# A change to a kernel

A Trainium2 kernel in raw Bass. Each change is traced through the code before it is run; then its result is given, and at the end why.

## The inputs

From the reference program:

~~~python
D_MODEL = 1024
BATCH = 1
SEQ = 256
DEPTH = 2
PLE_DIM = 256
D_FF = 2816
D_RNN = D_MODEL
RNN_BLOCKS = 16
RNN_BW = D_RNN // RNN_BLOCKS
CONV_W = 4
RG_C = 8.0
N_HEADS = 8
HEAD_DIM = 128
D_ATTN = N_HEADS * HEAD_DIM
Q_BLOCK = 128
N_IN = 2 * D_RNN + 3 * D_ATTN + N_HEADS + 2 * D_MODEL
EPS = 1e-6
GRID_W = 64
CTX_LEN = 256
CONV_WIDTH = 31
CONV_PAD = (CONV_WIDTH - 1) // 2
N_Q_HEADS = 16
N_KV_HEADS = 4
HEAD_DIM_2 = 64
WINDOW = 128
BLOCK = 128
ROPE_BASE = 10000.0
NORM_EPS = 1e-6
N_MOD = 9
N_CONV_LAYERS = (DEPTH + 1) // 2
N_ATTN_LAYERS = DEPTH // 2
Q_DIM = N_Q_HEADS * HEAD_DIM_2
KV_DIM = N_KV_HEADS * HEAD_DIM_2
_drawn_inputs = setup_inputs
def setup_inputs(seed=0):
    out = dict(first_inputs(seed))
    for name, value in second_inputs(seed + 1).items():
        if name != "x":
            out[name + "_2"] = value
    return out
def setup_inputs(seed=0):
    import zlib
    import numpy as np
    out = dict(_drawn_inputs(seed))
    spreads = {}
    factors = {'merge_b': 8.0,
     'rg_ba': 24.613,
     'rg_bx': 8.0,
     'q_norm': 5.802,
     'k_norm': 6.455,
     'ple_norm': 4.62,
     'ple_b_gate': 8.0,
     'conv_pw1_b_2': 8.0,
     'conv_dw_b_2': 5.441,
     'conv_ln_g_2': 2.688,
     'conv_ln_b_2': 7.131,
     'conv_pw2_b_2': 4.57,
     'attn_sink_2': 8.0}
    for name, (base, spread) in spreads.items():
        noise = np.random.default_rng([zlib.crc32(name.encode()), seed]).standard_normal(out[name].shape)
        drawn = base * np.exp(spread * noise) if base else spread * noise
        out[name] = __import__('jax').numpy.asarray(drawn.astype(out[name].dtype))
    for name, factor in factors.items():
        out[name] = (out[name] * factor).astype(out[name].dtype)
    return out
~~~

## The kernel

This version passes the check below. Parts that the changes do not touch are left out, as marked.

~~~python
import numpy as np
import concourse.bass as bass
from concourse import mybir
F32 = mybir.dt.float32
F32R = mybir.dt.float32r
ALU = mybir.AluOpType
ACT = mybir.ActivationFunctionType
AX_X = mybir.AxisListType.X
P = 128
T = 256
D = 1024
C = D // P
DEPTH = 2
# ... lines 14 to 33 left out
FFN_UNITS = 34
K_MIX, K_FFN2, K_PLE, K_LAYER = FFN_UNITS, FFN_UNITS + 40, 2 * FFN_UNITS + 40, 2 * FFN_UNITS + 48
K_SECOND = DEPTH * K_LAYER
K2_CONV, K2_PW2 = K_SECOND + FFN_UNITS, K_SECOND + FFN_UNITS + 8
K2_FFN2 = K2_PW2 + 4
K2_L1 = K2_FFN2 + FFN_UNITS
K2_KV = K2_L1 + FFN_UNITS
K2_Q, K2_WO, K2_FFN4 = K2_KV + 2, K2_KV + 6, K2_KV + 10
# ... lines 42 to 57 left out
BATCHES = batch_places()
PLACES = [k for places in BATCHES for k in places]
assert len(PLACES) == 2 * MOD_UNITS and PLACES == sorted(PLACES)
BATCH_AT = {places[0]: b for b, places in enumerate(BATCHES) if places[0] == places[-1]}
# ... lines 62 to 65 left out
SUM_AT = {places[-1]: b for b, places in SPREAD.items()}
P_TURN_AT, P_HIGH_AT, P_LOW_AT = ({l * K_LAYER + K_FFN2 + j: l for l in range(DEPTH)} for j in (26, 28, 29))
# ... lines 68 to 78 stand in the diff
RAW_OF_MOD = {i: r for r, (k, i) in enumerate(RING) if i is not None}
class Unit:
    def __init__(self, k):
        self.k = k
        self.par = k % 2
        self.raw = RAW_OF_UNIT.get(k, 0)
        self.slot = self.raw % 4
    def later(self, by):
# ... lines 87 to 94 stand in the diff
        for first in FFN_STARTS:
# ... lines 96 to 104 left out
    def lo_done(self, t):
        return 2 * self.k + t + 9
    def mm_done(self, t):
        return 2 * self.k + t + 9
    def banks_free(self):
        return self.k // 2 + 1
    def read_out(self):
        return self.k // 2 + 2
# ... lines 113 to 151 left out
    tok = np.arange(T)
    d = i % HD
    place = np.where((d // 32)[:, None] == 0, (tok // 64)[None, :], (tok % 64)[None, :]).astype(np.float32)
# ... lines 155 to 165 left out
def build(nc, A, out):
    off = [(nc.sbuf_base + 31) // 32 * 32]
    def sb(name, shape, dt=F32, at=None):
        size = 4 * int(np.prod(shape[1:]))
        where = off[0] if at is None else at
        if at is None:
            off[0] += (size + 31) // 32 * 32
        return nc.alloc_sbuf_tensor_at(name, shape, dt, offset=where)
# ... lines 174 to 179 stand in the diff
        hh_ctx_at = off[0] - 4 * C * T
        Hl = sb("Hl", [P, 2, C, T], F32R)
        hl_ctx_at = off[0] - 4 * C * T
        edges = sb("edges", [P, 7 * P], at=hl_ctx_at)
        fh_at = off[0]
        Fh = sb("Fh", [P, 2, C, T], F32R)
        fl_at = off[0]
        Fl = sb("Fl", [P, 2, C, T], F32R)
# ... lines 188 to 201 left out
        wh = sb("wh", [P, 2, C, 256], F32R)
        wl = sb("wl", [P, 2, C, 256], F32R)
# ... lines 204 to 212 left out
        Pp = sb("Pp", [P, 2, 512])
# ... lines 214 to 218 left out
        par = sb("par", [P, PAR_TILES, P])
# ... lines 220 to 261 left out
        ps = ctx.enter_context(nc.psum_tensor("ps", [P, 8, 512], F32))
        def sem(name):
            return ctx.enter_context(nc.semaphore(name))
        raw_full = [sem(f"raw_full{i}") for i in range(4)]
        hi_done, lo_done, mm_done = sem("hi_done"), sem("lo_done"), sem("mm_done")
        banks_free = [sem(f"banks_free{i}") for i in range(2)]
# ... lines 268 to 271 left out
        sqa_done, sqm_done = sem("sqa_done"), sem("sqm_done")
# ... lines 273 to 275 left out
        sq_done, ss_done, std_done, hp_done, hh_done, h_done = (
            sem(n) for n in ("sq_done", "ss_done", "std_done", "hp_done", "hh_done", "h_done"))
# ... lines 278 to 284 left out
        qk_sq, qk_ss, qk_std = sem("qk_sq"), sem("qk_ss"), sem("qk_std")
        f_mm, f_in, f_abs = sem("f_mm"), sem("f_in"), sem("f_abs")
        y_done, yh_done, ya_done = sem("y_done"), sem("yh_done"), sem("ya_done")
        wfh_done, wfs_there, low_there, rq_there, dneg_there, bc_done, qkn_done, s_done, nmax_done, exp_done, pn_done, tr_done, pt_done, pv_done, oh_done, \
            o_done = (sem(n) for n in ("wfh_done", "wfs_there", "low_there", "rq_there", "dneg_there", "bc_done", "qkn_done", "s_done", "nmax_done", "exp_done",
                                       "pn_done", "tr_done", "pt_done", "pv_done", "oh_done", "o_done"))
        r_done = sem("r_done")
# ... lines 292 to 298 stand in the diff
        shifted_in = [sem(f"shifted_in{i}") for i in range(2)]
        shifted_in_act = [sem(f"shifted_in_act{i}") for i in range(2)]
        cv_done, mu_mm, cen_done, csq_done, var_mm, mean_there, var_there, mb_done, cstd_done, z_done, zt_done, zp_done, zh_done, z_there = (
            sem(n) for n in ("cv_done", "mu_mm", "cen_done", "csq_done", "var_mm", "mean_there", "var_there", "mb_done", "cstd_done",
                             "z_done", "zt_done", "zp_done", "zh_done", "z_there"))
        rot_mm, rot_done, dup_mm, dup_done, sink_mm, sink_done = (
            sem(n) for n in ("rot_mm", "rot_done", "dup_mm", "dup_done", "sink_mm", "sink_done"))
# ... lines 306 to 318 left out
        def twice(ap):
# ... lines 320 to 325 stand in the diff
            return w[:, 0:kc_n, P * t:P * t + P]
        def sums_at(b):
            return sums_of[list(SPREAD).index(b) % 2]
        def squares_of(i, n, roomy=False, on_pe=False):
            if n == T:
                return Tt[:, i % 2 if on_pe else min(i, 1), :].rearrange("p (s t n) -> p s t n", s=1, t=2)
            if roomy and i in (1, 2):
                return Gb[:, 4 * (i - 1):4 * i, :].rearrange("p (s t) n -> p s t n", s=2)
            return (Pp if i == 0 else Tt)[:].rearrange("p s (t n) -> p s t n", t=2)
# ... lines 335 to 354 left out
        def _(sp):
# ... lines 356 to 382 left out
            def wait_for_slot(u):
# ... lines 384 to 386 left out
                if i is None:
                    sp.wait_ge(lo_done, Unit(k).lo_done(1))
                elif i in ADDED:
                    sp.wait_ge(mod_added, ADDED[i] + 1)
# ... lines 391 to 397 stand in the diff
                    rows = A["ada_w_2"][u.l].rearrange("(c p) n -> p c n", p=P)
# ... lines 399 to 409 left out
            def load_cols(u, w, col, kc=C, k0=0, before_member=None):
                rows = w.rearrange("(c p) n -> p c n", p=P)
                wait_for_slot(u)
                for h in (1, 0):
                    a, n = h * (kc // 2), kc // 2
                    sp.dma_start(raw[:, u.slot, a:a + n, :], rows[:, k0 + a:k0 + a + n, col:col + 256]) \
                        .then_inc(raw_full[u.slot], 16)
                load_members(u.k, before_member)
# ... lines 418 to 476 left out
            pw2 = A["conv_pw2_w_2"][0]
            def spread_taps(j):
                sp.wait_ge(u_done, j + 1)
                if j >= 2:
                    sp.wait_ge(dw_mm, j - 1)
                for g in range(2):
                    for r in range(QUAD):
                        sp.dma_start(shifted[32 * r:32 * r + 32, j % 2, g, :, :],
                                     upad[32 * g:32 * g + 32, j % 2, :, r:r + SHIFTED]).then_inc(shifted_in[j % 2], 16)
            for j in range(C):
                if j >= 6:
# ... lines 488 to 496 stand in the diff
            for i, j in enumerate((4, 5, 0, 1, 2, 3)):
                load_cols(Unit(K2_KV + i), A["attn_w_qkv_2"][0], 256 * j)
# ... lines 499 to 510 left out
        def _(pe):
            pe.sem_inc(mm_done, 8)
            pe.sem_inc(rg_mm, 1)
            pe.sem_inc(f_mm, 1)
            def keep_busy(b, n):
                for _ in range(n):
# ... lines 517 to 529 stand in the diff
                    for kc in range(kc_n):
# ... lines 531 to 549 left out
            def part(buf, n, s=0):
                if n == T:
                    return lambda kc: buf[:, s, kc, :]
                return lambda kc: buf[:, 0:2, kc, :]
            def h_ready(norm):
                return lambda kc: pe.wait_ge(h_done, norm * C + (kc + 1))
            def sum_rows(b, ap, n, start, stop):
                for g in range(4):
                    mm = nc.tensor.matmul(ps[32 * g:32 * g + 32, b, 0:n // 4], ones[:, 0:32], quarter(ap, g, n),
# ... lines 559 to 569 stand in the diff
            def sum_squares(norm, i):
                pe.wait_ge(sq_done, norm * 4 + (i + 1))
# ... lines 572 to 581 left out
            def modulation(b, ms):
                for m in ms:
                    u = ModUnit(b, m)
                    if m == 0:
                        if b == 0:
                            pe.wait_ge(c_there, 1)
                        else:
                            pe.wait_ge(mod_kept, b)
                    pe.wait_ge(raw_full[u.slot], u.raw_full())
                    for kc in range(C):
                        j = kc % 4
                        mm = nc.tensor.matmul(ps[32 * j:32 * j + 32, 5, 0:256],
                                              cs[:, kc, 2 * (BATCH - 1 - m):2 * (BATCH - 1 - m) + 32], raw[:, u.slot, kc, :],
                                              start=(m == 0 and kc < 4), stop=(m == BATCH - 1 and kc >= 4))
                    mm.then_inc(mod_mm, 1)
# ... lines 597 to 605 left out
            def turn_modulation(b):
                pe.wait_ge(mod_copied, b + 1)
                if b >= 1:
                    pe.wait_ge(mod_kept, b)
                for t in range(2):
                    mm = nc.tensor.matmul(ps[:, 5, T + 2 * BATCH * t:T + 2 * BATCH * (t + 1)],
                                          mod_rows[:, P * t:P * (t + 1)], co[:, CO_SUM:CO_SUM + 2 * BATCH],
                                          start=True, stop=True)
# ... lines 614 to 626 stand in the diff
                    mm = nc.tensor.transpose(ps[:, 7, i * P:(i + 1) * P], ptok[:, i % 2, (i // 2) * P:(i // 2 + 1) * P],
# ... lines 628 to 642 left out
            def ffn(k, fi, hn, n, after, next_stage=None, norm=None):
# ... lines 644 to 650 stand in the diff
                                linear(u, part(uh, n, 1), part(ul, n, 1), n, ready=u_ready(norm), together=False,
                                       between=norm_between(0, 12, 15))
                            else:
# ... lines 654 to 662 stand in the diff
                                pe.wait_ge(f_done, done + (kc + 1))
# ... lines 664 to 669 stand in the diff
                            turn_patch(P_TURN_AT[u.k])
# ... lines 671 to 877 left out
            keep_busy(6, 5)
            sums(9, False, 512)
# ... lines 880 to 886 stand in the diff
            def place_taps():
                for g in range(4):
                    for r in range(QUAD):
                        taps = par_taps[:, 0:8 * QUAD * QUADS].rearrange("p (q r c) -> p q r c", r=QUAD, c=C)[:, :, r, :]
                        mm = nc.tensor.matmul(ps[32 * r:32 * r + 32, 6, QUADS * C * g:QUADS * C * (g + 1)]
                                              .rearrange("p (q c) -> p q c", c=C),
                                              ident[:, 32 * g:32 * g + 32], taps, start=True, stop=True)
                mm.then_inc(taps4_mm, 1)
# ... lines 895 to 914 left out
            def moments(j):
                pe.wait_ge(cen_done if j < 2 else cv_done, j + 1)
                sum_rows(6, QK[:, :, j, :], 512, j == 0, j == C - 1)
# ... lines 918 to 926 stand in the diff
# ... lines 927 to 943 left out
            turn_modulation(BATCH_AT[K2_PW2])
# ... lines 945 to 952 stand in the diff
            pe.wait_ge(ro_in, 16)
            def rotate(i, src):
                ue = Unit(K2_KV if i == 0 else K2_Q + i - 1)
                pe.wait_ge(banks_free[ue.par], ue.read_out())
                if i >= 2:
                    pe.wait_ge(rot_done, i - 1)
                nc.tensor.matmul(two(ps[:, rot_bank(i), :]), ro[:, RO_ROT:RO_ROT + P], src, start=True, stop=True) \
# ... lines 960 to 980 stand in the diff
                    rotate(j, q_tiles(j - 1))
                linear(Unit(K2_Q + j), part(Hh, T), part(Hl, T), T, between={C: rotate_last} if j >= 1 else {})
# ... lines 983 to 1002 left out
            def turn_probs2(v):
                pe.wait_ge(pn2_done, v + 1)
                if v >= 1:
                    pe.wait_ge(pt2_done, v)
                for e in range(2):
                    for kb in range(4):
                        mm = nc.tensor.transpose(ps[:, 4 + e, kb * P:(kb + 1) * P], probs2[v % 2][e][:, kb * P:(kb + 1) * P],
                                                 ident)
                mm.then_inc(tr2_done, 1)
# ... lines 1012 to 1024 left out
            for back in (1, 2):
                ue = Unit(K2_WO - back)
                pe.wait_ge(banks_free[ue.par], ue.read_out())
            for i in range(-1, STEPS):
                if i + 1 < STEPS:
# ... lines 1030 to 1039 stand in the diff
                pe.wait_ge(e2_done, STEPS)
# ... lines 1041 to 1044 left out
                head_values2(STEPS - 1)
# ... lines 1046 to 1051 stand in the diff
                for b in range(2):
                    for i in range(4):
                        kc = 4 * b + i
                        pe.wait_ge(final_done, kc + 1)
                        mm = nc.tensor.transpose(ps[:, 2 * n + b, i * P:(i + 1) * P],
                                                 Xx[:, kc, n * P:(n + 1) * P], ident)
# ... lines 1058 to 1065 stand in the diff
                act.wait_ge(mm_done, u.split_free(t))
                n = u.depth()
                nc.scalar.activation(tile_of(wh[:, u.par], t, n), tile_of(raw[:, u.slot], t, n), ACT.Copy) \
                    .then_inc(hi_done, 1)
            def copy_modulation(b):
                act.wait_ge(mod_mm, BATCH * (b + 1))
                if b >= 1:
                    act.wait_ge(mod_turned, b)
                nc.scalar.activation(mod_rows, ps[:, 5, 0:T], ACT.Copy).then_inc(mod_copied, 1)
            def tanh_table():
                nc.scalar.activation(eps[:, 1:2], eps[:, 0:1], ACT.Tanh)
            def root_table():
                nc.scalar.activation(eps[:, 1:2], eps[:, 0:1], ACT.Sqrt)
# ... lines 1079 to 1081 left out
            def squares(norm_i, i, n, u=None, roomy=False):
                if i == 3:
                    root_table()
                if u is not None:
                    act.wait_ge(banks_free[u.par], u.read_out())
                on_pe = summed_on_pe(norm_i)
                if i >= 2 and on_pe:
                    act.wait_ge(sqm_done, 3 * norm_i + (i - 1))
                elif i >= 2 and not roomy:
                    act.wait_ge(sqa_done, 2 * (norm_i - 4 * DEPTH - 1) + (i - 1))
                dst = squares_of(i, n, roomy, on_pe)
# ... lines 1093 to 1098 stand in the diff
                    kc = 2 * i + t
# ... lines 1100 to 1111 left out
            def deferred_norm(norm_i):
# ... lines 1113 to 1117 left out
                nc.scalar.activation(inverse_root(norm_i), ps[:, 4, 0:T], ACT.Copy).then_inc(r_there, 1)
            def norm(norm_i, n, with_h=None, shift=None, after=None):
                batch = BATCH_AT[after] if after else None
                act.wait_ge(ss_done, norm_i + 1)
                nc.scalar.activation(Rr[:, 0:n // 4], ps[:, 4, 0:n // 4], ACT.Sqrt, bias=eps[:, 0:1], scale=1.0 / D) \
                    .then_inc(std_done, 1)
# ... lines 1124 to 1144 stand in the diff
                        if u.k == 4:
# ... lines 1146 to 1161 left out
                        elif kind == "G":
                            act.wait_ge(mm_done, u.mm_done(0))
# ... lines 1164 to 1170 stand in the diff
                        if kind == "G":
                            act.wait_ge(banks_free[u.par], u.read_out())
                            dst = Fh[:, 0, i, :] if n == T else Fh[:, 0:2, i, :]
                            src = Pp[:, u.par, 0:n] if n == T else two(Pp[:, u.par, :])
                            nc.scalar.activation(dst, src, ACT.Copy).then_inc(fh_done, 1)
# ... lines 1176 to 1190 left out
            for l in range(DEPTH):
# ... lines 1192 to 1322 left out
                for j in range(4):
# ... lines 1324 to 1334 left out
                    u = u.later(1)
# ... lines 1336 to 1347 stand in the diff
            act.wait_ge(turned_out, 8)
# ... lines 1349 to 1386 left out
            for kc in range(C):
# ... lines 1388 to 1390 left out
                nc.scalar.activation(two(Tt[:, kc % 2, :]), QK[:, :, kc, :], ACT.Tanh, scale=tiny[:, kc:kc + 1],
                                     bias=tiny[:, 8 + kc:9 + kc])
                nc.scalar.activation(two(scaled[:, kc % 4, :]), QK[:, :, kc, :], ACT.Identity,
                                     scale=par[:, 2, R_LNG + kc:R_LNG + kc + 1],
                                     bias=par[:, 2, R_LNB + kc:R_LNB + kc + 1]).then_inc(zt_done, 1)
# ... lines 1396 to 1407 stand in the diff
            norm(11, 512, 4, shift(0, 2), after=K2_FFN2)
# ... lines 1409 to 1460 left out
        def _(dve):
            dve.sem_inc(lo_done, 8)
            dve.sem_inc(banks_free[0], 1)
            dve.sem_inc(banks_free[1], 1)
# ... lines 1465 to 1472 stand in the diff
                V.tensor_tensor(tile_of(wl[:, u.par], t, n), tile_of(raw[:, u.slot], t, n),
                                tile_of(wh[:, u.par], t, n).bitcast(F32), ALU.subtract).then_inc(lo_done, 1)
# ... lines 1475 to 1497 left out
                    .then_inc(p_there, 1)
# ... lines 1499 to 1530 stand in the diff
                    stt(S1[:, i, :, s], MOD[:, l, (3 * i + 1) * C:(3 * i + 2) * C, s], 1.0, par[:, 2, r:r + C],
# ... lines 1532 to 1535 left out
            def keep_modulation(b):
# ... lines 1537 to 1567 left out
            def ffn(k, fi, n, after, gate=None, norm=None):
                for g, units in groups_of(k):
                    for j, (kind, i, u) in enumerate(units):
# ... lines 1571 to 1576 left out
                        if u.k in P_LOW_AT:
# ... lines 1578 to 1583 stand in the diff
                            keep_modulation(0)
                        adding = ADD_AT.get(u.k)
                        last = g == 2 and kind == "O"
# ... lines 1587 to 1622 left out
                        elif gate is None:
                            dve.wait_ge(mm_done, u.mm_done(1))
                            x = Xx[:, 2 * i:2 * i + 2, :]
                            stt(x, pair(u), 0.25, x, ALU.mult, ALU.add).then_inc(banks_free[u.par], 1)
                            if last and i == 3 and deferred(after):
                                unscaled_low(after, i - 1)
                                unscaled_low(after, i)
# ... lines 1630 to 1637 stand in the diff
                            if n == T:
                                o, p, h = Fl[:, 0, i, :], Pp[:, u.par, 0:n], Fh[:, 0, i, :]
# ... lines 1640 to 1651 stand in the diff
                dve.drain()
# ... lines 1653 to 1727 left out
            for l in range(DEPTH):
# ... lines 1729 to 1935 left out
                for j in range(4):
# ... lines 1937 to 1943 left out
                    dve.wait_ge(mm_done, u.mm_done(1))
# ... lines 1945 to 1947 left out
                    stt(x, two(Ss[:]), 0.5, x, ALU.mult, ALU.add).then_inc(banks_free[u.par], 1)
                    if l == 0 and j >= 1:
# ... lines 1950 to 1957 stand in the diff
                return lambda kc, s: G1[:, i, kc, s:s + 1]
            def shift(l, i):
                return lambda kc, s: MOD[:, l, (3 * i) * C + kc, s:s + 1]
# ... lines 1961 to 1967 left out
# ... lines 1968 to 1974 stand in the diff
            V.tensor_scalar(par[:, 4, 0:PAR_ROWS[4]], par[:, 4, 0:PAR_ROWS[4]], 0.5, None, ALU.mult)
# ... lines 1976 to 1982 stand in the diff
            def centre_first():
# ... lines 1984 to 2003 left out
# ... lines 2004 to 2009 stand in the diff
                    dve.wait_ge(shifted_in_act[j % 2], 8 * 16 * (j // 2))
                pb = upad[:, u.par]
                stt(pb[:, :, PAD:PAD + T], two(Tt[:, u.par, :]), 1.0, two(Ss[:]), ALU.add, ALU.mult).then_inc(u_done, 1)
# ... lines 2013 to 2017 left out
                for tap in range(QUAD * PE_QUADS[j], TAPS):
                    i = tap - QUAD * PE_QUADS[j]
                    w = par[:, 3 + tap // 16, (tap % 16) * 8 + j:(tap % 16) * 8 + j + 1]
                    acc, src = two(Pp[:, i % 2, :]), pb[:, :, tap:tap + T]
# ... lines 2022 to 2066 left out
            for kc in range(C):
# ... lines 2068 to 2075 left out
                    z_low(kc - 1)
# ... lines 2077 to 2098 stand in the diff
            def rotated(i, tiles):
# ... lines 2100 to 2107 left out
            dve.wait_ge(mm_done, u.mm_done(1))
            V.tensor_copy(kraw, ps[:, 2 * u.par:2 * u.par + 2, :]).then_inc(banks_free[u.par], 1)
# ... lines 2110 to 2112 left out
            dve.wait_ge(mm_done, u.mm_done(1))
# ... lines 2114 to 2119 stand in the diff
                lo(u.later(2), 0)
                if j >= 1:
                    rotated(j, Qb[:, 2 * (j - 1):2 * j, :])
                else:
                    dve.wait_ge(mm_done, Unit(K2_Q).mm_done(0))
# ... lines 2125 to 2166 left out
            for j in range(4):
                u = Unit(K2_WO + j)
# ... lines 2169 to 2178 stand in the diff
                stt(Xx[:, kc, :], Xx[:, kc, :], par[:, 2, R_FING + kc:R_FING + kc + 1], ps[:, 4, 0:T], ALU.mult, ALU.mult) \
# ... lines 2180 to 2197 left out
~~~

## The check

Each version is built for the chip and then run in the instruction-level simulator with its race detector on. The run must end, and the outputs must be finite and agree with the reference within bounds. A version can fail by a data race, a semaphore race, a deadlock, NaN or inf, wrong values, a read of memory that it has not written, or a refusal by the build. The simulator fills memory that was never written with NaN and refuses most reads of bytes that still belong to an earlier tile.

## Change 1, to the kernel above

~~~diff
--- before.py
+++ after.py
@@ -68,11 +68,13 @@
 COPY_AT = {places[-1] + 1: b for b, places in SPREAD.items()}
 TURN_AT = {places[-1] + 2: b for b, places in SPREAD.items()}
 KEEP_AT = {places[-1] + 3: b for b, places in SPREAD.items()}
+LOADED_AFTER = [k + (b in BATCH_AT.values() and m > 0) for b, places in enumerate(BATCHES) for m, k in enumerate(places)]
+assert LOADED_AFTER == sorted(LOADED_AFTER)
 def ring_order():
     out = []
     for k in range(K2_END):
         out.append((k, None))
-        out += [(None, i) for i, place in enumerate(PLACES) if place == k]
+        out += [(None, i) for i, place in enumerate(LOADED_AFTER) if place == k]
     return out
 RING = ring_order()
 RAW_OF_UNIT = {k: r for r, (k, i) in enumerate(RING) if i is None}
@@ -87,8 +89,6 @@
         return Unit(self.k + by)
     def last(self):
         return self.k >= K2_END
-    def held(self):
-        return self.k - 1 in BATCH_AT
     def depth(self):
         if self.k < K_SECOND and self.k % K_LAYER >= K_PLE:
             return C if (self.k % K_LAYER - K_PLE) % 2 == 0 else PLE // P
@@ -174,6 +174,7 @@
     from contextlib import ExitStack
     ctx = ExitStack()
     with ctx:
+        XX = sb("XX", [P, 2, C, T], at=off[0])
         Xx = sb("Xx", [P, C, T])
         Xc = sb("Xc", [P, C, T])
         Hh = sb("Hh", [P, 2, C, T], F32R)
@@ -292,7 +293,7 @@
         mp_done, mh_done, m_done = sem("mp_done"), sem("mh_done"), sem("m_done")
         p_in, p_turned, pth_done, p_there = (
             sem(n) for n in ("p_in", "p_turned", "pth_done", "p_there"))
-        mod_added = sem("mod_added")
+        mod_added, half_added, sqh_done = sem("mod_added"), sem("half_added"), sem("sqh_done")
         mod_mm, mod_copied, mod_turned, mod_kept, ro_in = (
             sem(n) for n in ("mod_mm", "mod_copied", "mod_turned", "mod_kept", "ro_in"))
         u_done, taps4_mm, blocks_there, dw_mm = (sem(n) for n in ("u_done", "taps4_mm", "blocks_there", "dw_mm"))
@@ -320,6 +321,8 @@
             return ap.rearrange("p (s n) -> p s n", s=1).to_broadcast([P, 2, ap.shape[1]])
         def conv_bank(j):
             return 0 if j == C - 1 else 4 + j % 2
+        def parts_before(hn):
+            return 2 * C * (min(hn, 7) - DEPTH)
         def number(norm):
             return norm + 2 if isinstance(norm, int) and norm > 10 else norm + 1
         def tile_of(w, t, kc_n=C):
@@ -391,7 +394,7 @@
                 else:
                     sp.wait_ge(mod_mm, i + 1)
             def load_members(k, before_member=None):
-                for m, i in enumerate(i for i, place in enumerate(PLACES) if place == k):
+                for m, i in enumerate(i for i, place in enumerate(LOADED_AFTER) if place == k):
                     if before_member:
                         before_member(m)
                     u = ModUnit(i // BATCH, i % BATCH)
@@ -488,9 +491,13 @@
                     spread_taps(j - 6)
                 load_pair(Unit(K2_CONV + j), pw1[:, :, :, P * j:P * j + P])
             spread_taps(2)
-            load_cols(Unit(K2_PW2), pw2, 0, before_member=lambda m: spread_taps(3 + m))
-            spread_taps(7)
-            for j in range(1, 4):
+            load_cols(Unit(K2_PW2), pw2, 0, before_member=lambda m: spread_taps(3))
+            def before_members(m):
+                spread_taps(4 + m)
+                if m == 2:
+                    spread_taps(7)
+            load_cols(Unit(K2_PW2 + 1), pw2, 256, before_member=before_members)
+            for j in range(2, 4):
                 load_cols(Unit(K2_PW2 + j), pw2, 256 * j)
             load_ffn(K2_FFN2, A["ffn2_wi_2"][0], A["ffn2_wo_2"][0])
             load_ffn(K2_L1, A["ffn1_wi_2"][1], A["ffn1_wo_2"][1])
@@ -517,13 +524,47 @@
                     nc.tensor.matmul(ps[:, b, 0:P], ident, ident, start=True, stop=True)
             def out_of(u, t, n):
                 return bank(u, t, n) if n == T else two(bank(u, t))
+            def three_products(u, xh, xl, n, kc, t, kc_n=C):
+                w = slice(P * t, P * t + P)
+                o = out_of(u, t, n)
+                nc.tensor.matmul(o, wh[:, u.par, kc, w], xh(kc), start=(kc == 0), stop=False)
+                nc.tensor.matmul(o, wh[:, u.par, kc, w], xl(kc), start=False, stop=False)
+                return nc.tensor.matmul(o, wl[:, u.par, kc, w], xh(kc), start=False, stop=(kc == kc_n - 1))
+            def value_products(u, kc):
+                for t in range(4):
+                    tok = slice((t % 2) * P, (t % 2) * P + P)
+                    o = ps[:, 2 * u.par + t // 2, (t % 2) * T:(t % 2 + 1) * T]
+                    nc.tensor.matmul(o, Hh[:, t // 2, kc, tok], wh[:, u.par, kc, :], start=(kc == 0 and t % 2 == 0), stop=False,
+                                     skip_group_check=True)
+                    nc.tensor.matmul(o, Hl[:, t // 2, kc, tok], wh[:, u.par, kc, :], start=False, stop=False,
+                                     skip_group_check=True)
+                    mm = nc.tensor.matmul(o, Hh[:, t // 2, kc, tok], wl[:, u.par, kc, :], start=False, stop=(kc == C - 1),
+                                          skip_group_check=True)
+                if kc == C - 1:
+                    mm.then_inc(mm_done, 2)
+            def two_units(u, xh, xl, n, ready, behind, after_first=None, second=None):
+                v = u.later(1)
+                def chunk(w, kc):
+                    for t in range(2):
+                        mm = three_products(w, xh, xl, n, kc, t)
+                        if kc == C - 1:
+                            mm.then_inc(mm_done, 1)
+                pe.wait_ge(lo_done, u.lo_done(1))
+                pe.wait_ge(banks_free[u.par], u.banks_free())
+                for kc in range(C + behind):
+                    if kc < C:
+                        ready(kc)
+                        chunk(u, kc)
+                    if kc == C - 1 and after_first is not None:
+                        after_first()
+                    if kc == behind:
+                        pe.wait_ge(lo_done, v.lo_done(1))
+                        pe.wait_ge(banks_free[v.par], v.banks_free())
+                    if kc >= behind:
+                        (second or chunk)(v, kc - behind)
             def linear(u, xh, xl, n, kc_n=C, ready=None, tiles=(0, 1), together=True, between={}):
                 def products(kc, t):
-                    w = slice(P * t, P * t + P)
-                    o = out_of(u, t, n)
-                    nc.tensor.matmul(o, wh[:, u.par, kc, w], xh(kc), start=(kc == 0), stop=False)
-                    nc.tensor.matmul(o, wh[:, u.par, kc, w], xl(kc), start=False, stop=False)
-                    return nc.tensor.matmul(o, wl[:, u.par, kc, w], xh(kc), start=False, stop=(kc == kc_n - 1))
+                    return three_products(u, xh, xl, n, kc, t, kc_n)
                 if ready is not None and len(tiles) == 2 and together:
                     pe.wait_ge(lo_done, u.lo_done(1))
                     pe.wait_ge(banks_free[u.par], u.banks_free())
@@ -559,11 +600,13 @@
                                           start=start, stop=stop)
                 return mm
             def sums(norm, last, n):
-                if last:
-                    pe.wait_ge(sq_done, norm * 4 + 4)
-                else:
+                if not last:
                     pe.wait_ge(sqa_done, 2 * (norm - 4 * DEPTH - 1) + 2)
                 for t in range(2):
+                    if last and t == 0 and norm > 4 * DEPTH + 1:
+                        pe.wait_ge(sqh_done, norm - 4 * DEPTH - 1)
+                    elif last:
+                        pe.wait_ge(sq_done, norm * 4 + 4)
                     mm = sum_rows(4, squares_of(3 if last else 0, n)[:, :, t], n, not last and t == 0, last and t == 1)
                 if last:
                     mm.then_inc(ss_done, 1)
@@ -614,13 +657,13 @@
                 mm.then_inc(mod_turned, 1)
             def norm_sums(norm, n, after):
                 b = BATCH_AT[after]
-                modulation(b, (0, 1))
+                modulation(b, (1,))
                 sums(norm, False, n)
                 sums(norm, True, n)
-                modulation(b, (2, 3))
+                modulation(b, (2,))
                 spread_roots(4, number(norm), n)
-                turn_modulation(b)
-                keep_busy(6, 11 if n > T else 5)
+                modulation(b, (3,))
+                keep_busy(6, 5)
             def turn_patch(l):
                 pe.wait_ge(p_in, l * 16 + 16)
                 for i in range(4):
@@ -644,7 +687,11 @@
                 for g, units in groups_of(k):
                     held = GROUPS[g]
                     for j, (kind, i, u) in enumerate(units):
-                        if kind == "G" and norm is not None:
+                        if kind == "G" and norm is None and g == 0 and i < 2:
+                            if i == 0:
+                                two_units(u, part(Hh, n), part(Hl, n), n, h_ready(hn), 2)
+                                turn_modulation(BATCH_AT[k])
+                        elif kind == "G" and norm is not None:
                             uh, ul = unscaled(norm)
                             first = g == 0 and i == 0
                             if first and norm == 0:
@@ -654,9 +701,7 @@
                                 linear(u, part(uh, n, 1), part(ul, n, 1), n, ready=u_ready(norm) if first else None,
                                        between=norm_between(norm) if first else {})
                         elif kind == "G":
-                            if u.k == K2_FFN4 + 1:
-                                keep_busy(6, 8)
-                            linear(u, part(Hh, n), part(Hl, n), n, ready=h_ready(hn) if i == 0 else None)
+                            linear(u, part(Hh, n), part(Hl, n), n)
                         else:
                             done = fi * FC + g * 8
                             def ready(kc, done=done):
@@ -664,6 +709,8 @@
                             linear(u, part(Fh, n), part(Fl, n), n, held, ready if i == 0 else None)
                         if g == 2 and kind == "O" and i >= 1 and summed_on_pe(after):
                             sum_squares(after, i - 1)
+                        if g == 2 and (kind, i) == ("O", 2) and next_stage in BATCH_AT:
+                            modulation(BATCH_AT[next_stage], (0,))
                         if u.k == 1:
                             turn_params()
                         if u.k in P_TURN_AT:
@@ -880,7 +927,6 @@
             sums(9, True, 512)
             keep_busy(6, 5)
             spread_roots(4, 10, 512)
-            turn_modulation(b)
             keep_busy(6, 9)
             pe.wait_ge(turned_out, 8)
             ffn(K_SECOND, 4, 2, 512, 10, K2_CONV)
@@ -918,9 +964,11 @@
                 pe.wait_ge(csq_done, j + 1)
                 sum_rows(7, two(conv_sq[:, j % 2, :]), 512, j == 0, j == C - 1).then_inc(var_mm, 1)
             for j in range(C):
-                linear(Unit(K2_CONV + j), part(Hh, 512), part(Hl, 512), 512, ready=h_ready(3) if j == 0 else None)
                 if j == 0:
-                    place_taps()
+                    two_units(Unit(K2_CONV), part(Hh, 512), part(Hl, 512), 512, h_ready(3), 2, after_first=place_taps)
+                    turn_modulation(BATCH_AT[K2_CONV])
+                elif j >= 2:
+                    linear(Unit(K2_CONV + j), part(Hh, 512), part(Hl, 512), 512)
                 if j == 2:
                     first_mean()
                 if j >= 1:
@@ -945,8 +993,10 @@
             def z_ready(kc):
                 pe.wait_ge(z_there, kc + 1)
             keep_busy(1, 31)
-            for j in range(4):
-                linear(Unit(K2_PW2 + j), part(Fh, 512), part(Fl, 512), 512, ready=z_ready if j == 0 else None)
+            two_units(Unit(K2_PW2), part(Fh, 512), part(Fl, 512), 512, z_ready, 1)
+            linear(Unit(K2_PW2 + 2), part(Fh, 512), part(Fl, 512), 512)
+            modulation(BATCH_AT[K2_FFN2], (0,))
+            linear(Unit(K2_PW2 + 3), part(Fh, 512), part(Fl, 512), 512)
             norm_sums(11, 512, K2_FFN2)
             ffn(K2_FFN2, 5, 4, 512, 12, K2_L1)
             ffn(K2_L1, 6, 5, 512, 13, K2_KV)
@@ -960,21 +1010,8 @@
                     .then_inc(rot_mm, 1)
             def q_tiles(i):
                 return Qb[:, 2 * i:2 * i + 2, :]
-            u = Unit(K2_KV)
-            linear(u, part(Hh, 512), part(Hl, 512), 512, ready=h_ready(6))
-            u = u.later(1)
-            keep_busy(6, 8)
-            pe.wait_ge(lo_done, u.lo_done(1))
-            pe.wait_ge(banks_free[u.par], u.banks_free())
-            for t in range(4):
-                tok = slice((t % 2) * P, (t % 2) * P + P)
-                o = ps[:, 2 * u.par + t // 2, (t % 2) * T:(t % 2 + 1) * T]
-                for kc in range(C):
-                    nc.tensor.matmul(o, Hh[:, t // 2, kc, tok], wh[:, u.par, kc, :], start=(kc == 0), stop=False)
-                    nc.tensor.matmul(o, Hl[:, t // 2, kc, tok], wh[:, u.par, kc, :], start=False, stop=False)
-                    mm = nc.tensor.matmul(o, Hh[:, t // 2, kc, tok], wl[:, u.par, kc, :], start=False,
-                                          stop=(kc == C - 1))
-            mm.then_inc(mm_done, 2)
+            two_units(Unit(K2_KV), part(Hh, 512), part(Hl, 512), 512, h_ready(6), 2, second=value_products)
+            turn_modulation(BATCH_AT[K2_KV])
             rotate(0, kraw[:, :, 0:T])
             for j in range(4):
                 def rotate_last(j=j):
@@ -1030,10 +1067,10 @@
                     scores2(i + 1)
                 if i == -1:
                     rotate(4, q_tiles(3))
+                if i >= 1:
+                    turn_probs2(i - 1)
                 if i >= 2:
                     head_values2(i - 2)
-                if i >= 1:
-                    turn_probs2(i - 1)
             def o2_ready(kc):
                 pe.wait_ge(o2_done, kc + 1)
             def values_before_last():
@@ -1046,6 +1083,8 @@
             for j in range(4):
                 linear(Unit(K2_WO + j), part(Fh, T), part(Fl, T), T, ready=o2_ready if j == 0 else None,
                        between={0: values_before_last, 3: last_turn, 6: last_values} if j == 0 else {})
+                if j == 2:
+                    modulation(BATCH_AT[K2_FFN4], (0,))
             norm_sums(14, T, K2_FFN4)
             ffn(K2_FFN4, 7, 7, T, 15)
             for n in range(2):
@@ -1058,8 +1097,8 @@
                     mm.then_inc(out_mm, 1)
         @block.scalar
         def _(act):
-            def hi(u, t, late=False):
-                if u.last() or (u.held() and not late):
+            def hi(u, t):
+                if u.last():
                     return
                 if t == 0:
                     act.wait_ge(raw_full[u.slot], u.raw_full())
@@ -1093,6 +1132,18 @@
                 for s in reversed(range(n // T)):
                     ins = nc.scalar.activation(dst[:, s], (Xx, Xc)[s][:, 2 * i:2 * i + 2, :], ACT.Square)
                 ins.then_inc(sq_done, 1)
+            def last_squares(norm_i, n, u):
+                root_table()
+                dst = squares_of(3, n)
+                for t in range(2):
+                    if t == 0:
+                        act.wait_ge(half_added, norm_i - 4 * DEPTH - 1)
+                        act.wait_ge(sqa_done, 2 * (norm_i - 4 * DEPTH - 1) + 2)
+                    else:
+                        hi(u.later(2), 1)
+                        act.wait_ge(banks_free[u.par], u.read_out())
+                    nc.scalar.activation(dst[:, :, t], XX[:, 0:n // T, 6 + t, :], ACT.Square) \
+                        .then_inc(sq_done if t else sqh_done, 1)
             def unscaled_high(norm_i, i):
                 uh, gain = unscaled(norm_i)[0], gain_of(norm_i)
                 for t in range(2):
@@ -1124,21 +1175,13 @@
                 if with_h is None:
                     tanh_table()
                     return
-                if batch is not None:
-                    copy_modulation(batch)
                 for kc in range(C):
-                    act.wait_ge(hp_done, (with_h - DEPTH) * C + (kc + 1))
                     for s in range(n // T):
+                        act.wait_ge(hp_done, parts_before(with_h) + n // T * kc + s + 1)
                         src = Pp[:, kc % 2, s * T:(s + 1) * T]
-                        if shift is None:
-                            ins = nc.scalar.activation(Hh[:, s, kc, :], src, ACT.Copy)
-                        else:
-                            ins = nc.scalar.activation(Hh[:, s, kc, :], src, ACT.Identity, bias=shift(kc, s))
-                    ins.then_inc(hh_done, 1)
+                        nc.scalar.activation(Hh[:, s, kc, :], src, ACT.Identity, bias=shift(kc, s)).then_inc(hh_done, 1)
+                copy_modulation(batch)
                 tanh_table()
-                if after:
-                    hi(Unit(after + 1), 0, True)
-                    hi(Unit(after + 1), 1, True)
             def ffn(k, fi, n, after, norm=None):
                 for g, units in groups_of(k):
                     for j, (kind, i, u) in enumerate(units):
@@ -1164,7 +1207,8 @@
                             nc.scalar.activation(Tt[:, u.par, 0:n], bank(u, 0, n), ACT.Tanh, scale=0.5) \
                                 .then_inc(tanh_done, 1)
                         if g == 2 and (kind, i) == ("O", 3):
-                            squares(after, i, n, u)
+                            last_squares(after, n, u)
+                            continue
                         hi(u.later(2), 1)
                         if g == 2 and kind == "O" and i < 3:
                             squares(after, i, n, u)
@@ -1336,12 +1380,15 @@
                     if l == 0:
                         last_add(4, j, u)
                         continue
-                    hi(u.later(2), 0)
-                    hi(u.later(2), 1)
+                    if j < 3:
+                        hi(u.later(2), 0)
+                        hi(u.later(2), 1)
                     squares(l * 4 + 4, j, T, u)
             def shift(l, i):
                 return lambda kc, s: MOD[:, l, (3 * i) * C + kc, s:s + 1]
             norm(8, T)
+            hi(Unit(K_SECOND + 1), 0)
+            hi(Unit(K_SECOND + 1), 1)
             for b in range(4):
                 act.wait_ge(turned, b + 6)
                 nc.scalar.activation(Xc[:, 2 * b:2 * b + 2, :], two(ps[:, b, :]), ACT.Copy).then_inc(turned_out, 1)
@@ -1396,12 +1443,13 @@
                 if kc >= 1:
                     z_high(kc - 1)
             z_high(C - 1)
-            hi(Unit(K2_PW2 + 1), 0, True)
-            hi(Unit(K2_PW2 + 1), 1, True)
             def adding_units(k, n, after):
                 for j in range(4):
                     u = Unit(k + j)
                     hi(u.later(2), 0)
+                    if j == 3:
+                        last_squares(after, n, u)
+                        continue
                     hi(u.later(2), 1)
                     squares(after, j, n, u)
             adding_units(K2_PW2, 512, 11)
@@ -1465,8 +1513,8 @@
             V = nc.vector
             def stt(o, in0, scalar, in1, op0, op1):
                 return V.scalar_tensor_tensor(out=o, in0=in0, scalar=scalar, in1=in1, op0=op0, op1=op1)
-            def lo(u, t, late=False):
-                if u.last() or (u.held() and not late):
+            def lo(u, t):
+                if u.last():
                     return
                 dve.wait_ge(hi_done, u.hi_done(t))
                 n = u.depth()
@@ -1499,32 +1547,24 @@
             def deferred_norm(norm_i):
                 dve.wait_ge(std_done, norm_i + 1)
                 V.reciprocal(Rr[:, 0:T // 4], Rr[:, 0:T // 4]).then_inc(rs_done, 1)
-            def norm(norm_i, n, hn, gain, shift=None, after=None):
+            def norm(norm_i, n, hn, gain, shift):
                 rms(norm_i, n)
                 def product(kc):
                     for s in range(n // T):
                         x = (Xx, Xc)[s]
-                        ins = stt(Pp[:, kc % 2, s * T:(s + 1) * T], x[:, kc, :], gain(kc, s), ps[:, 4, s * T:(s + 1) * T],
-                                  ALU.mult, ALU.mult)
-                    ins.then_inc(hp_done, 1)
+                        stt(Pp[:, kc % 2, s * T:(s + 1) * T], x[:, kc, :], gain(kc, s), ps[:, 4, s * T:(s + 1) * T],
+                            ALU.mult, ALU.mult).then_inc(hp_done, 1)
                 product(0)
                 product(1)
                 for kc in range(C):
-                    dve.wait_ge(hh_done, (hn - DEPTH) * C + (kc + 1))
                     for s in range(n // T):
+                        dve.wait_ge(hh_done, parts_before(hn) + n // T * kc + s + 1)
                         p, h = Pp[:, kc % 2, s * T:(s + 1) * T], Hh[:, s, kc, :].bitcast(F32)
-                        if shift is None:
-                            ins = V.tensor_tensor(Hl[:, s, kc, :], p, h, ALU.subtract)
-                        else:
-                            ins = stt(Hl[:, s, kc, :], p, shift(kc, s), h, ALU.add, ALU.subtract)
+                        ins = stt(Hl[:, s, kc, :], p, shift(kc, s), h, ALU.add, ALU.subtract)
                     ins.then_inc(h_done, 1)
                     if kc + 2 < C:
                         dve.drain()
                         product(kc + 2)
-                if after:
-                    keep_modulation(BATCH_AT[after])
-                    lo(Unit(after + 1), 0, True)
-                    lo(Unit(after + 1), 1, True)
             def scale_const(l, i):
                 r = R_NORM + (3 * l + i) * C
                 for s in range(2):
@@ -1578,6 +1618,8 @@
                             patch_low(P_LOW_AT[u.k])
                         if u.k in KEEP_AT:
                             keep_modulation(KEEP_AT[u.k])
+                        if u.k == k + 2 and k in BATCH_AT:
+                            keep_modulation(BATCH_AT[k])
                         if u.k in LAM_AT:
                             lam_step(*LAM_AT[u.k])
                         if u.k == K_LAYER + 1:
@@ -1630,8 +1672,7 @@
                         else:
                             if adding:
                                 add_modulation(*adding)
-                            dve.wait_ge(mm_done, u.mm_done(1))
-                            add_gated(u, i, n, gate)
+                            add_gated(u, i, n, gate, last and i == 3)
                         lo(u.later(2), 1)
                         if kind == "G":
                             dve.wait_ge(fh_done, done + (i + 1))
@@ -1640,12 +1681,16 @@
                             else:
                                 o, p, h = Fl[:, 0:2, i, :], two(Pp[:, u.par, :]), Fh[:, 0:2, i, :]
                             V.tensor_tensor(o, p, h.bitcast(F32), ALU.subtract).then_inc(f_done, 1)
-            def add_gated(u, i, n, gate):
+            def add_gated(u, i, n, gate, halves=False):
                 for t in range(2):
                     kc = 2 * i + t
+                    if halves or t == 0:
+                        dve.wait_ge(mm_done, u.mm_done(t if halves else 1))
                     for s in range(n // T):
                         x = (Xx, Xc)[s][:, kc, :]
                         ins = stt(x, ps[:, 2 * u.par + t, s * T:(s + 1) * T], gate(kc, s), x, ALU.mult, ALU.add)
+                    if halves and t == 0:
+                        ins.then_inc(half_added, 1)
                 ins.then_inc(banks_free[u.par], 1)
             def log1p_ratio(o, e, acc):
                 V.tensor_scalar(acc, e, 2.0, None, ALU.add)
@@ -1950,8 +1995,9 @@
                         unscaled_low(4, j - 1)
                     if l == 0 and j == 3:
                         unscaled_low(4, j)
-                    lo(u.later(2), 0)
-                    lo(u.later(2), 1)
+                    if (l, j) != (1, 3):
+                        lo(u.later(2), 0)
+                        lo(u.later(2), 1)
             def gain(i):
                 return lambda kc, s: S1[:, i, kc, s:s + 1]
             def gate(i):
@@ -1968,7 +2014,9 @@
             for i in (1, 2):
                 add_squares(9, i, 512, roomy=True)
                 dve.drain()
-            norm(9, 512, 2, gain(0), shift(0, 0), K_SECOND)
+            lo(Unit(K_SECOND + 1), 0)
+            lo(Unit(K_SECOND + 1), 1)
+            norm(9, 512, 2, gain(0), shift(0, 0))
             V.tensor_scalar(tiny[:, 40:48], par[:, 2, R_PW1B + C:R_PW1B + 2 * C], 0.5, None, ALU.mult)
             V.tensor_scalar(tiny[:, 0:16], par[:, 2, R_LNG:R_LNG + 16], 0.5, None, ALU.mult)
             V.tensor_scalar(par[:, 3, :], par[:, 3, :], 0.5, None, ALU.mult)
@@ -1976,7 +2024,7 @@
             V.memset(upad[:], 0.0)
             dve.drain()
             ffn(K_SECOND, 4, 512, 10, gate(0))
-            norm(10, 512, 3, gain(1), shift(0, 1), K2_CONV)
+            norm(10, 512, 3, gain(1), shift(0, 1))
             def add_tap_sums(j):
                 dve.wait_ge(dw_mm, j + 1)
                 V.tensor_tensor(QK[:, :, j, :], QK[:, :, j, :], two(ps[:, conv_bank(j), :]), ALU.add).then_inc(cv_done, 1)
@@ -2004,6 +2052,8 @@
             for j in range(C):
                 u = Unit(K2_CONV + j)
                 lo(u.later(2), 0)
+                if j == 1:
+                    keep_modulation(BATCH_AT[K2_CONV])
                 dve.wait_ge(banks_free[u.par], u.read_out())
                 if j >= 2:
                     dve.wait_ge(shifted_in[j % 2], 8 * 16 * (j // 2))
@@ -2077,22 +2127,19 @@
                 dve.drain()
             z_low(C - 1)
             keep_modulation(BATCH_AT[K2_PW2])
-            for t in range(2):
-                lo(Unit(K2_PW2 + 1), t, True)
             dve.drain()
             for j in range(4):
                 u = Unit(K2_PW2 + j)
                 lo(u.later(2), 0)
                 if j >= 2:
                     add_squares(11, j - 1, 512)
-                dve.wait_ge(mm_done, u.mm_done(1))
-                add_gated(u, j, 512, gate(1))
+                add_gated(u, j, 512, gate(1), j == 3)
                 lo(u.later(2), 1)
-            norm(11, 512, 4, gain(2), shift(0, 2), K2_FFN2)
+            norm(11, 512, 4, gain(2), shift(0, 2))
             ffn(K2_FFN2, 5, 512, 12, gate(2))
-            norm(12, 512, 5, gain(0), shift(1, 0), K2_L1)
+            norm(12, 512, 5, gain(0), shift(1, 0))
             ffn(K2_L1, 6, 512, 13, gate(0))
-            norm(13, 512, 6, gain(1), shift(1, 1), K2_KV)
+            norm(13, 512, 6, gain(1), shift(1, 1))
             cos, sin = ro[:, RO_COS:RO_COS + T], ro[:, RO_SIN:RO_SIN + T]
             def both(ap):
                 return ap.rearrange("p (s n) -> p s n", s=1).to_broadcast([P, 2, T])
@@ -2114,6 +2161,7 @@
             V.tensor_copy(v2, ps[:, 2 * u.par:2 * u.par + 2, :].rearrange("p b (t d) -> p (b t) d", t=2)) \
                 .then_inc(banks_free[u.par], 1)
             lo(u.later(2), 1)
+            keep_modulation(BATCH_AT[K2_KV])
             rotated(0, kraw[:, :, 0:T])
             for j in range(4):
                 u = Unit(K2_Q + j)
@@ -2169,10 +2217,9 @@
                 lo(u.later(2), 0)
                 if j >= 2:
                     add_squares(14, j - 1, T)
-                dve.wait_ge(mm_done, u.mm_done(1))
-                add_gated(u, j, T, gate(1))
+                add_gated(u, j, T, gate(1), j == 3)
                 lo(u.later(2), 1)
-            norm(14, T, 7, gain(2), shift(1, 2), K2_FFN4)
+            norm(14, T, 7, gain(2), shift(1, 2))
             ffn(K2_FFN4, 7, T, 15, gate(2))
             rms(15, T)
             for kc in range(C):
~~~

### Trace

1. The hunks, in order.
   - `LOADED_AFTER` moves members m>0 of a one-place batch behind unit k+1; `held` goes.
   - `XX` overlays `Xx` and `Xc`; `half_added` and `sqh_done` are new; `parts_before` is new.
   - SP splits the PW2 members and `spread_taps`.
   - PE gains `three_products`, `value_products` and `two_units`; `sums` splits its waits; `norm_sums` spreads the modulation; `turn_modulation` moves behind the first two units; `turn_probs2` and `head_values2` swap.
   - ACT gains `last_squares`; `norm` counts parts per s; `copy_modulation` moves behind the h loop.
   - DVE: `norm` counts per s, `add_gated` gets halves, `keep_modulation` moves.

2. `XX = sb("XX", [P, 2, C, T], at=off[0])` does not advance `off`. `Xx` then takes 4·8·256 = 8192 bytes at that offset, already 32-aligned, and `Xc` the next 8192. So `XX[:, 1, c]` is `Xc[:, c]`. For n=512, `dst[:, :, t]` is [P,2,256] and `XX[:, 0:2, 6+t, :]` is [P,2,256]. For n=256 both are [P,1,256]. The bytes were written as `Xx`/`Xc`. Shapes and contents match.

3. Ring order for a batch at k, with unit k at position r: mod0 r+1, unit k+1 r+2, mods 1 to 3 at r+3 to r+5, unit k+2 r+6. Slot waits, where the three ring places before unit k hold units k-3 to k-1: mod0 needs lo of k-3, k+1 needs lo of k-2, mod1 needs lo of k-1, mod2 needs lo of k, mod3 needs mod0's `mod_mm`. Does mod0 arrive for the early `modulation(.., (0,))` between units k-2 and k-1? It needs only lo of k-3, which precedes PE's unit k-3, except at K2_FFN2, where it needs `mod_mm` from mod3 of the PW2 batch. Does k+1 split without the held exception? Its raw load no longer sits behind mods 1 to 3, and its `wh` needs unit k-1's products, issued before the norm. No cycle.

4. PW2 loads. SP: unit PW2, tap 3, mod0, unit PW2+1 (needs lo of CONV+6), tap 4, mod1 (lo of CONV+7), tap 5, mod2 (lo of PW2), taps 6 and 7, mod3. Could tap 4 hang on lo of CONV+6? That is split in DVE trip j=4, whose wait is `8 * 16 * (4 // 2)` = 256 on `shifted_in[0]`, taps 0 and 2. Trip 6 needs tap 4 and splits PW2; tap 5 does not need it; tap 6 follows mod2. Trip 7 needs taps 1, 3, 5 = 384. All of these are available. Where PE runs this batch's modulation is left out; no printed line places it too early.

5. `two_units`, behind=2: kc=0,1 run u only; at kc=2 it waits for v's lo and banks; kc=7 ends u with two increments on `mm_done`; kc=8,9 finish v. So the counts stay in unit order. u and v use banks of opposite parity. v's lo comes from the previous stage's last trip, or for K_SECOND+1 from the lines after `norm(8, T)` on ACT and before `norm(9` on DVE. Both precede the norm PE consumes.

6. `value_products`: two groups share a bank. At kc=0 t=0 has start, t=1 has none. The Trainium skill's PSUM page says a first matmul clears written-bits across the whole bank on the quadrants it writes, and a later flagless one overwrites where bits are clear. t=1 comes after t=0's start and is never cleared again, so both halves accumulate correctly. The last matmul adds 2, as before.

7. `norm` counts. `parts_before`: hn 2 gives 0, 3 gives 16, 6 gives 64, 7 gives 80. Five norms of 512 make 16 parts each, so 80 stands before norm 14, which adds 8. DVE runs `product(kc + 2)` only after both s of kc were met on `hh_done` and a drain, so `Pp[:, kc % 2]` is free. ACT waits for each part. It closes.

8. `half_added`: increments come from norms 10 (ffn), 11 (PW2), 12, 13, 14 (WO), 15: one each. Wait values norm-9 are 1 to 6. `sqh_done` follows the same count, and PE waits only for norm > 9. `last_squares` also waits `sqa_done` 2(norm-9)+2, the second addition, so `Tt` is free; DVE issues that addition before `add_gated`. The t=1 square waits for `banks_free`. On t=0 DVE reads bank 2·par while PE may write 2·par+1: different banks.

9. Could `last_squares` run for a layer ffn, where `gate is None` never increments `half_added`? There the wait value would be negative, and such a wait could not hold the square behind the addition. The printed ACT line stands under g == 2 and `("O", 3)`; whether an earlier branch takes deferred norms is in lines left out. The PLE loop shows the pattern `last_add(4, j, u)` then `continue`, and the DVE ffn treats `deferred(after)` specially. Both DVE and ACT norm calls printed with h are only for norms 9 to 14. The question stays open, with no printed failure.

10. Modulation timing. `copy_modulation` now follows the h loop; PE's `spread_roots` and `modulation(b, (3,))` need nothing from it, and `turn_modulation` waits `mod_copied`. `keep_modulation` in ffn stands at k+2, before the first O unit; at conv it stands at the head of j=1. Bank 5 is rewritten by taps of j=1, since `conv_bank(1)` is 5. Those taps need `shifted_in`, which SP starts after `u_done` 2, incremented by DVE after the keep's reads. The engine queue is FIFO, so the reads precede. The next batch's m=0 waits `mod_kept`.

11. At K2_KV, `turn_modulation` writes bank 5 and `rotate(0` follows, waiting only for the kraw copy, which DVE issues before the keep. If `rot_bank(0)` were 5, PE and DVE would meet; its definition is left out. `rotate(1` waits Q0's read-out, which stands after the keep. At WO, `modulation` m=0 writes bank 5 after `last_values`, which follows the last transposed probabilities.

12. Swap: `turn_probs2(i - 1)` before `head_values2(i - 2)`. The turn needs `pt2_done` i-1, from the previous trip's turn, so no hang. Does the copy of turn i-1 overwrite probabilities that head i-2 still reads? With two buffers it replaces those of i-3, whose head was issued a trip earlier and, per the skill's TensorE page, completes in program order. The buffer count is left out.

13. Weighing: the rewritten counters, ring positions and PSUM group all agree. The riskiest new access is ACT's early square of `XX[:, :, 6]`, closed by `act.wait_ge(half_added, norm_i - 4 * DEPTH - 1)`. Open points, in order of risk, are the layer ffn path, the probability buffers and `rot_bank(0)`; each could give a failure, none follows from printed lines. The forecast is a pass.

Verdict before the run: it passes the check (chance of passing: 73 in 100).

### Result

The version read memory that it had not written, or went out of bounds.

~~~text
RuntimeError: Attempt to read data for sbuf tensor XX_49 (id: 6) accessed memory that's potentially conflicting with
  - Xx_50 (line 173, 
~~~

## Trying a fix

The message, cut after `(line 173,`, refuses a read through `XX_49` because its bytes potentially conflict with `Xx_50`. The change's line `XX = sb("XX", [P, 2, C, T], at=off[0])` leaves `off` where it is, so `Xx` takes bytes 0 to 8191 of that range and `Xc` the next 8192. Additions write under those two names; nothing printed writes `XX`. Its only printed read is `XX[:, 0:n // T, 6 + t, :]` in `last_squares`, which therefore asks for bytes owned by another tensor. Step 2 matched addresses and shapes but not ownership. A repair must read the sums under the names that wrote them. Squaring each s from `Xx` or `Xc`, as `squares` does, supplies this. Making both names views of `XX` would also reach left-out uses. No other printed read names `XX`.

~~~diff
--- before.py
+++ after.py
@@ -175,5 +175,4 @@
     ctx = ExitStack()
     with ctx:
-        XX = sb("XX", [P, 2, C, T], at=off[0])
         Xx = sb("Xx", [P, C, T])
         Xc = sb("Xc", [P, C, T])
@@ -1143,6 +1142,7 @@
                         hi(u.later(2), 1)
                         act.wait_ge(banks_free[u.par], u.read_out())
-                    nc.scalar.activation(dst[:, :, t], XX[:, 0:n // T, 6 + t, :], ACT.Square) \
-                        .then_inc(sq_done if t else sqh_done, 1)
+                    for s in reversed(range(n // T)):
+                        ins = nc.scalar.activation(dst[:, s, t], (Xx, Xc)[s][:, 6 + t, :], ACT.Square)
+                    ins.then_inc(sq_done if t else sqh_done, 1)
             def unscaled_high(norm_i, i):
                 uh, gain = unscaled(norm_i)[0], gain_of(norm_i)
~~~

Each square now reads the tensor that the addition wrote, and the increment hangs on the last of the one or two activations, as in `squares`, so `sqh_done` and `sq_done` keep their counts. The early half stays behind `half_added`. Removing `XX` frees no space and moves no address. What remains is a fault that the refusal hid: the layer `ffn` path, the probability buffers, or `rot_bank(0)` beside bank 5. These weigh more than the patch itself. Chance of passing: 77 in 100.

The patched version passed the check.

The message shows that the read under `XX` was refused, and the pass shows that the squares work under the writing names; the patched version was not run on a chip. It squares the same bytes into the same places, so it quiets an ownership objection without adding order. It gives up the single activation over both halves when n is 512. No other printed line reads through `XX`. The doubts about left-out lines did not show in this run.

## Why change 1 failed

The rule comes from the check's own statement: most reads of bytes that still belong to an earlier tile are refused. The bytes belong to the tensor under whose name they were written, here `Xx` and `Xc`, although `XX` was allocated before them; an equal address does not pass them on. Before the change, `squares` took its source from `(Xx, Xc)[s]`, so the additions and the squares used the same names.

On a chip the bytes at those addresses are the same in both versions, and the waits on `half_added` and `banks_free` order the read after the additions, so only the checker objects (not run).

The trace in hindsight. Step 2 stopped short: what it says of addresses and shapes holds, but it does not settle whether the read is allowed. It found the overlay exactly, then closed it with "The bytes were written as `Xx`/`Xc`. Shapes and contents match." It took equal addresses as enough and did not ask whether a read under a third name may take those bytes. The three `sb` calls each reach `nc.alloc_sbuf_tensor_at`, and the check's statement answered the question. Step 13 named the failing access itself, the square of `XX[:, :, 6]`, but closed it with a semaphore wait, which gives order and not ownership.

Step 9's open question and those on the probability buffers and `rot_bank(0)` showed no failure in the run of the patched version.

To carry over. When a change adds a second allocation over bytes already named, check for each read which allocation wrote those bytes; matching addresses and a semaphore order do not satisfy a simulator that tracks ownership per tensor, while a read under the name that wrote them meets the ownership rule and still needs its order.
